# Reworked start-up of the 4096-cube fp16 matmul with bias and tanh: new contraction-index layout for the first eight k-tiles, TensorE transposes, three-part k split and load order

A Trainium2 kernel in Tile, reviewed for correctness before it was run.

## The reference

~~~python
import numpy as np
def setup_inputs():
    m, k, n = 4096, 4096, 4096
    return {
        "a": np.random.randn(m, k).astype(np.float32),
        "b": np.random.randn(k, n).astype(np.float32),
        "bias": np.random.randn(n).astype(np.float32),
    }
def reference(a: np.ndarray, b: np.ndarray, bias: np.ndarray) -> np.ndarray:
    return np.tanh(np.matmul(a, b) + bias)
import numpy as _np_drawn
_drawn = setup_inputs
def setup_inputs():
    _np_drawn.random.seed(43460892)
    return _drawn()
~~~

## The kernel before

This version passed the check below.

~~~python
from contextlib import ExitStack
import concourse.bass as bass
import concourse.tile as tile
from concourse import bass_utils, mybir
from concourse._compat import with_exitstack
from concourse.bass import ds, ts
P = 128
Q = 4
QP = 32
NB = 512
fp32 = mybir.dt.float32
fp16 = mybir.dt.float16
@with_exitstack
def kernel_body(
    ctx: ExitStack,
    tc: tile.TileContext,
    a: bass.AP,
    b: bass.AP,
    bias: bass.AP,
    out: bass.AP,
):
    nc = tc.nc
    M, K = a.shape
    K2, N = b.shape
    assert (M, K, K2, N) == (4096, 4096, 4096, 4096)
    KQ = K // Q
    KT = K // P
    MT = M // P
    NCW = 1024
    NC = N // NCW
    J = NCW // NB
    TB = 4
    G = 4
    KS = 8
    AN = 3
    WARM = 24
    singles = ctx.enter_context(tc.tile_pool(name="singles", bufs=1))
    bpool = ctx.enter_context(tc.tile_pool(name="bpool", bufs=2))
    anat = ctx.enter_context(tc.tile_pool(name="anat", bufs=AN))
    atp = ctx.enter_context(tc.tile_pool(name="atp", bufs=4))
    biasp = ctx.enter_context(tc.tile_pool(name="biasp", bufs=2))
    opool = ctx.enter_context(tc.tile_pool(name="opool", bufs=4))
    psum = ctx.enter_context(tc.tile_pool(name="psum", bufs=8, space=bass.MemoryType.PSUM))
    zeros = singles.tile([P, 2 * NB], fp16, name="zeros")
    nc.vector.memset(zeros, 0.0)
    warm_a = psum.tile([P, NB], fp32, name="ps")
    warm_b = psum.tile([P, NB], fp32, name="ps")
    def mm_held(ps, rhs):
        nc.tensor.add_instruction(
            mybir.InstMatmult(
                name=nc.get_next_instruction_name(),
                start_tensor_calc=True,
                stop_tensor_calc=True,
                tile_size=(P, P),
                tile_position=(0, 0),
                ldweights=False,
                ins=[
                    nc.tensor.lower_ap(rhs, opt=False),
                    nc.tensor.lower_ap(zeros[:, :P], opt=False, for_matmul_weights=True),
                ],
                outs=[nc.tensor.lower_ap(ps)],
            )
        )
    with tc.tile_critical():
        nc.tensor.ldweights(zeros[:, :P])
        for i in range(WARM):
            mm_held(warm_a if i % 2 else warm_b, zeros[:, :NB])
    ctx.enter_context(tc.manual_schedule())
    def new_b():
        return [
            bpool.tile([P, TB, NCW], fp16, name=f"b_{i}", tag=f"b_{i}") for i in range(KT // TB)
        ]
    def load_b(bt, n0, t0, nt, q):
        src = b[ds(q * KQ + t0 * QP, nt * QP), ds(n0, NCW)]
        nc.gpsimd.dma_start(
            out=bt[t0 // TB][ds(q * QP, QP), ds(t0 % TB, nt), :],
            in_=src.rearrange("(t p) n -> p t n", p=QP),
        )
    def load_a(m0, nmb, t0, nt):
        an = anat.tile([P, nmb, nt * QP], fp16, name="an")
        for q in range(Q):
            src = a[ds(m0, nmb * QP), ds(q * KQ + t0 * QP, nt * QP)]
            nc.gpsimd.dma_start(
                out=an[ds(q * QP, QP), :, :],
                in_=src.rearrange("(mb p) k -> p mb k", p=QP),
            )
        return an
    def transpose_a(at, an, mb0, t0, nt):
        nc.vector.transpose(
            at[:, ds(t0, nt), :].rearrange("P t (mb p) -> P mb t p", p=QP),
            an[:, ds(mb0, Q), :].rearrange("P mb (t k) -> P mb t k", k=QP),
        )
    def load_bias(bias_bc, n0):
        src = bias[ds(n0, NCW)]
        nc.gpsimd.dma_start(
            out=bias_bc,
            in_=bass.AP(tensor=src.tensor, offset=src.offset, ap=[[0, P], *src.ap]),
        )
    queue, live, staged = [], [0], {}
    def pump():
        while queue and (queue[0][0] is None or live[0] < AN):
            key, uses, load = queue.pop(0)
            made = load()
            if key is not None:
                live[0] += 1
                staged[key] = [made, uses]
    def want_a(key, uses, *where):
        queue.append((key, uses, lambda: load_a(*where)))
    def want(load):
        queue.append((None, 0, load))
    def turn(at, key, mb0, t0, nt):
        pump()
        transpose_a(at, staged[key][0], mb0, t0, nt)
        staged[key][1] -= 1
        if not staged[key][1]:
            live[0] -= 1
            pump()
    def mm(ps, at, bt, t, j, start, stop):
        nc.tensor.matmul(
            ps, at[:, t, :], bt[t // TB][:, t % TB, ts(j, NB)], start=start, stop=stop
        )
    def finish(ps, addend, mi, c0, w=NB, o_sb=None, pieces=1):
        if o_sb is None:
            o_sb = opool.tile([P, w], fp32, name="o_sb")
        w //= pieces
        for i in range(pieces):
            piece = ds(i * w, w)
            nc.vector.tensor_tensor(
                out=o_sb[:, piece], in0=ps[:, piece], in1=addend[:, piece], op=mybir.AluOpType.add
            )
            nc.scalar.activation(
                o_sb[:, piece], o_sb[:, piece], mybir.ActivationFunctionType.Tanh
            )
            nc.sync.dma_start(out=out[ds(mi * P, P), ds(c0 + i * w, w)], in_=o_sb[:, piece])
    b_cur = new_b()
    spill = [
        bpool.tile([P, 4, NB], fp32, name=f"spill_{i}", tag=f"b_{i}") for i in range(2 * G * J // 4)
    ]
    ats = [atp.tile([P, KT, P], fp16, name="at") for m in range(G)] + [
        bpool.tile([P, KT, P], fp16, name=f"atx_{m}", tag=f"b_{4 + m}") for m in range(G)
    ]
    def aside(m, j):
        return spill[(m * J + j) // 4][:, (m * J + j) % 4, :]
    def put_aside(ps, m, j):
        nc.vector.tensor_tensor(
            out=aside(m, j), in0=ps, in1=bias_bc[:, ts(j, NB)], op=mybir.AluOpType.add
        )
    def end(ps, m, j):
        finish(ps, aside(m, j), m, j * NB, o_sb=aside(m, j))
    def banks():
        return [[psum.tile([P, NB], fp32, name="ps") for j in range(J)] for m in range(G)]
    def load_b_all(t0, nt):
        for q in range(Q):
            load_b(b_cur, 0, t0, nt, q)
    def across(ps, ms, t0, nt, first):
        for t in range(t0, t0 + nt):
            for m in ms:
                for j in range(J):
                    mm(ps[m][j], ats[m], b_cur, t, j, t == first, False)
    def down(ps, t0, t1, done):
        for m in range(G):
            for j in range(J):
                for t in range(t0, t1):
                    mm(ps[m][j], ats[m], b_cur, t, j, False, t == t1 - 1)
                done(ps[m][j], m, j)
    def group1(t0, t1, done, before):
        for m in range(G, 2 * G):
            for j in range(J):
                ps = psum.tile([P, NB], fp32, name="ps")
                for t in range(t0, t1):
                    mm(ps, ats[m], b_cur, t, j, t == t0, t == t1 - 1)
                before(m, j)
                done(ps, m, j)
    TA = 8
    want_a("g0a", 2, 0, 2 * Q, 0, KS)
    want(lambda: load_b_all(0, 2))
    want_a("g0b", 2, 2 * P, 2 * Q, 0, KS)
    for t in range(2, KS, 2):
        want(lambda t=t: load_b_all(t, 2))
    bias_bc = biasp.tile([P, NCW], fp32, name="bias_bc")
    want(lambda: load_bias(bias_bc, 0))
    want_a("g1a", 2, 4 * P, 2 * Q, 0, KS)
    want_a("g1b", 2, 6 * P, 2 * Q, 0, KS)
    for t in range(KS, KT, TA):
        want_a(("g0", t), G, 0, G * Q, t, TA)
        for u in range(t, t + TA, TB):
            want(lambda u=u: load_b_all(u, TB))
    for m in range(G):
        want_a(("g1", m), 1, (G + m) * P, Q, KS, KT - KS)
    todo = [(c, mi) for c in range(NC) for mi in range(MT) if (c, mi) >= (0, 2 * G)]
    ps = banks()
    turn(ats[0], "g0a", 0, 0, KS)
    turn(ats[1], "g0a", Q, 0, KS)
    across(ps, (0, 1), 0, 2, 0)
    turn(ats[2], "g0b", 0, 0, KS)
    turn(ats[3], "g0b", Q, 0, KS)
    across(ps, (2, 3), 0, 2, 0)
    across(ps, range(G), 2, KS - 4, 0)
    def turn1(m):
        turn(ats[G + m], "g1a" if m < 2 else "g1b", (m % 2) * Q, 0, KS)
    def aside0(ps, m, j):
        put_aside(ps, m, j)
        if (m, j) == (1, 1):
            turn1(0)
    down(ps, KS - 2, KS, aside0)
    turn1(1)
    def turn0(t, m):
        turn(ats[m], ("g0", t), m * Q, t, TA)
    def before1(m, j):
        if m < 6 and j == 0:
            turn1(m - 2)
        if m == 6:
            turn0(KS, j)
        if m == 7:
            turn0(KS, 2 + j)
    group1(0, KS, put_aside, before1)
    ps = banks()
    for t in range(KS, KT, TA):
        if t > KS:
            for m in range(G):
                turn0(t, m)
        across(ps, range(G), t, TA - TB if t + TA == KT else TA, KS)
    def turn2(m):
        turn(ats[G + m], ("g1", m), 0, KS, KT - KS)
    def end0(ps, m, j):
        end(ps, m, j)
        if (m, j) == (1, 1):
            turn2(0)
    down(ps, KT - TB, KT, end0)
    ahead = 3
    at_q = []
    def want_row(i):
        want_a(i, 1, todo[i][1] * P, Q, 0, KT)
    def new_at(i):
        at = atp.tile([P, KT, P], fp16, name="at")
        turn(at, i, 0, 0, KT)
        at_q.append(at)
    for i in range(ahead):
        want_row(i)
    def before2(m, j):
        if j == 0 and m < 2 * G - 1:
            turn2(m + 1 - G)
        elif m == 2 * G - 1:
            new_at(j)
    group1(KS, KT, end, before2)
    bias_next = None
    for i, (c, mi) in enumerate(todo):
        if mi == 0:
            b_cur, bias_bc = b_next, bias_next
        if c + 1 < NC and mi == (2 * G if c == 0 else 0):
            b_next = new_b()
            left = [(s, q) for s in range(KT // TB) for q in range(Q)]
        if i + ahead < len(todo):
            want_row(i + ahead)
        for s, q in left[:2]:
            want(lambda s=s, q=q, c=c, bt=b_next: load_b(bt, (c + 1) * NCW, s * TB, TB, q))
        left = left[2:]
        if c + 1 < NC and mi == MT - 4:
            bias_next = biasp.tile([P, NCW], fp32, name="bias_bc")
            want(lambda c=c, bb=bias_next: load_bias(bb, (c + 1) * NCW))
        pump()
        if i + 2 < len(todo):
            new_at(i + 2)
        at = at_q.pop(0)
        for j in range(J):
            halves = 2 if i == len(todo) - 1 and j == J - 1 else 1
            w = NB // halves
            for h in range(halves):
                ps = psum.tile([P, w], fp32, name="ps")
                c0 = j * NB + h * w
                for t in range(KT):
                    nc.tensor.matmul(
                        ps,
                        at[:, t, :],
                        b_cur[t // TB][:, t % TB, ds(c0, w)],
                        start=t == 0,
                        stop=t == KT - 1,
                    )
                finish(ps, bias_bc[:, ds(c0, w)], mi, c * NCW + c0, w, pieces=halves)
_INS = ['a', 'b', 'bias']
_OUTS = [((4096, 4096), 'float32')]
def kernel(**inputs):
    import numpy as _np
    import concourse.bacc as _bacc
    import concourse.tile as _tile
    from concourse import mybir as _mybir
    from concourse.bass_utils import run_bass_kernel_spmd as _run
    nc = _bacc.Bacc("TRN2", target_bir_lowering=False, num_devices=1)
    arrays, args = {}, []
    for name in _INS:
        a = _np.ascontiguousarray(inputs[name])
        if a.dtype.kind in "iu":
            a = a.astype(_np.int64)
        arrays[f"in_{name}_dram"] = a
        args.append(nc.dram_tensor(f"in_{name}_dram", a.shape, _mybir.dt.from_np(a.dtype), kind="ExternalInput").ap())
    for i, (shape, dtype) in enumerate(_OUTS):
        dt = _mybir.dt.from_np(_np.dtype(dtype))
        args.append(nc.dram_tensor(f"out_{i}_dram", shape, dt, kind="ExternalOutput").ap())
    with _tile.TileContext(nc) as tc:
        kernel_body(tc, *args)
    r = _run(nc, [arrays], core_ids=[0])
    got = tuple(r.results[0][f"out_{i}_dram"] for i in range(len(_OUTS)))
    return got[0]
~~~

## The change

The change aims to start useful matmuls sooner. The first k-tiles of `a` arrive in natural layout and are transposed on TensorE against an identity. The first k-tile of `b` comes over the sync queue in fp32 and is cast on ScalarE. The low eight k-tiles take an interleaved index (four consecutive k per partition). The first eight row blocks are accumulated in three k ranges (0–8, 8–16, 16–32), with partial sums kept in spill tiles and the bias added there. The last output pieces leave on two DMA queues.

~~~diff
--- before.py
+++ after.py
@@ -22,9 +22,8 @@
     nc = tc.nc
     M, K = a.shape
     K2, N = b.shape
     assert (M, K, K2, N) == (4096, 4096, 4096, 4096)
-    KQ = K // Q
     KT = K // P
     MT = M // P
     NCW = 1024
     NC = N // NCW
@@ -32,68 +31,57 @@
     TB = 4
     G = 4
     KS = 8
     AN = 3
-    WARM = 24
+    BL = 4
+    KM = 16
+    WARM = 9
     singles = ctx.enter_context(tc.tile_pool(name="singles", bufs=1))
     bpool = ctx.enter_context(tc.tile_pool(name="bpool", bufs=2))
     anat = ctx.enter_context(tc.tile_pool(name="anat", bufs=AN))
     atp = ctx.enter_context(tc.tile_pool(name="atp", bufs=4))
     biasp = ctx.enter_context(tc.tile_pool(name="biasp", bufs=2))
     opool = ctx.enter_context(tc.tile_pool(name="opool", bufs=4))
     psum = ctx.enter_context(tc.tile_pool(name="psum", bufs=8, space=bass.MemoryType.PSUM))
-    zeros = singles.tile([P, 2 * NB], fp16, name="zeros")
-    nc.vector.memset(zeros, 0.0)
-    warm_a = psum.tile([P, NB], fp32, name="ps")
-    warm_b = psum.tile([P, NB], fp32, name="ps")
-    def mm_held(ps, rhs):
-        nc.tensor.add_instruction(
-            mybir.InstMatmult(
-                name=nc.get_next_instruction_name(),
-                start_tensor_calc=True,
-                stop_tensor_calc=True,
-                tile_size=(P, P),
-                tile_position=(0, 0),
-                ldweights=False,
-                ins=[
-                    nc.tensor.lower_ap(rhs, opt=False),
-                    nc.tensor.lower_ap(zeros[:, :P], opt=False, for_matmul_weights=True),
-                ],
-                outs=[nc.tensor.lower_ap(ps)],
-            )
-        )
-    with tc.tile_critical():
-        nc.tensor.ldweights(zeros[:, :P])
-        for i in range(WARM):
-            mm_held(warm_a if i % 2 else warm_b, zeros[:, :NB])
     ctx.enter_context(tc.manual_schedule())
     def new_b():
         return [
             bpool.tile([P, TB, NCW], fp16, name=f"b_{i}", tag=f"b_{i}") for i in range(KT // TB)
         ]
+    def load_b_low(queue, dst, n0, t0, nt):
+        src = b[ds(t0 // BL * BL * P, P * BL), ds(n0, NCW)].rearrange("(x t) n -> x t n", t=BL)
+        queue.dma_start(out=dst, in_=src[:, ds(t0 % BL, nt), :])
     def load_b(bt, n0, t0, nt, q):
-        src = b[ds(q * KQ + t0 * QP, nt * QP), ds(n0, NCW)]
+        src = b[ds(P * KS + (q * (KT - KS) + t0 - KS) * QP, nt * QP), ds(n0, NCW)]
         nc.gpsimd.dma_start(
             out=bt[t0 // TB][ds(q * QP, QP), ds(t0 % TB, nt), :],
             in_=src.rearrange("(t p) n -> p t n", p=QP),
         )
+    def split(t0, nt):
+        low = [(t, BL) for t in range(t0, min(t0 + nt, KS), BL)]
+        t = max(t0, KS)
+        return low + ([(t, t0 + nt - t)] if t0 + nt > t else [])
     def load_a(m0, nmb, t0, nt):
         an = anat.tile([P, nmb, nt * QP], fp16, name="an")
-        for q in range(Q):
-            src = a[ds(m0, nmb * QP), ds(q * KQ + t0 * QP, nt * QP)]
-            nc.gpsimd.dma_start(
-                out=an[ds(q * QP, QP), :, :],
-                in_=src.rearrange("(mb p) k -> p mb k", p=QP),
-            )
+        for t, n in split(t0, nt):
+            for q in (0, 2, 1, 3):
+                k = t * P + q * BL * QP if t < KS else P * KS + (q * (KT - KS) + t - KS) * QP
+                src = a[ds(m0, nmb * QP), ds(k, n * QP)]
+                nc.gpsimd.dma_start(
+                    out=an[ds(q * QP, QP), :, ds((t - t0) * QP, n * QP)],
+                    in_=src.rearrange("(mb p) k -> p mb k", p=QP),
+                )
         return an
     def transpose_a(at, an, mb0, t0, nt):
-        nc.vector.transpose(
-            at[:, ds(t0, nt), :].rearrange("P t (mb p) -> P mb t p", p=QP),
-            an[:, ds(mb0, Q), :].rearrange("P mb (t k) -> P mb t k", k=QP),
-        )
-    def load_bias(bias_bc, n0):
+        for t, n in split(t0, nt):
+            order = "P mb (k t) -> P mb t k" if t < KS else "P mb (t k) -> P mb t k"
+            nc.vector.transpose(
+                at[:, ds(t, n), :].rearrange("P t (mb p) -> P mb t p", p=QP),
+                an[:, ds(mb0, Q), ds((t - t0) * QP, n * QP)].rearrange(order, k=QP),
+            )
+    def load_bias(bias_bc, n0, queue):
         src = bias[ds(n0, NCW)]
-        nc.gpsimd.dma_start(
+        queue.dma_start(
             out=bias_bc,
             in_=bass.AP(tensor=src.tensor, offset=src.offset, ap=[[0, P], *src.ap]),
         )
     queue, live, staged = [], [0], {}
@@ -118,21 +106,21 @@
     def mm(ps, at, bt, t, j, start, stop):
         nc.tensor.matmul(
             ps, at[:, t, :], bt[t // TB][:, t % TB, ts(j, NB)], start=start, stop=stop
         )
-    def finish(ps, addend, mi, c0, w=NB, o_sb=None, pieces=1):
+    def finish(ps, addend, mi, c0, w=NB, o_sb=None, queues=(nc.sync,)):
         if o_sb is None:
-            o_sb = opool.tile([P, w], fp32, name="o_sb")
-        w //= pieces
-        for i in range(pieces):
+            o_sb = opool.tile([P, w], fp32, name="o_sb", tag="o_sb")
+        w //= len(queues)
+        for i, queue in enumerate(queues):
             piece = ds(i * w, w)
             nc.vector.tensor_tensor(
                 out=o_sb[:, piece], in0=ps[:, piece], in1=addend[:, piece], op=mybir.AluOpType.add
             )
             nc.scalar.activation(
                 o_sb[:, piece], o_sb[:, piece], mybir.ActivationFunctionType.Tanh
             )
-            nc.sync.dma_start(out=out[ds(mi * P, P), ds(c0 + i * w, w)], in_=o_sb[:, piece])
+            queue.dma_start(out=out[ds(mi * P, P), ds(c0 + i * w, w)], in_=o_sb[:, piece])
     b_cur = new_b()
     spill = [
         bpool.tile([P, 4, NB], fp32, name=f"spill_{i}", tag=f"b_{i}") for i in range(2 * G * J // 4)
     ]
@@ -141,25 +129,33 @@
     ]
     def aside(m, j):
         return spill[(m * J + j) // 4][:, (m * J + j) % 4, :]
     def put_aside(ps, m, j):
+        nc.scalar.copy(aside(m, j), ps)
+    def add_aside(ps, m, j):
         nc.vector.tensor_tensor(
-            out=aside(m, j), in0=ps, in1=bias_bc[:, ts(j, NB)], op=mybir.AluOpType.add
+            out=aside(m, j), in0=ps, in1=aside(m, j), op=mybir.AluOpType.add
+        )
+    def add_bias(m, j):
+        nc.vector.tensor_tensor(
+            out=aside(m, j), in0=aside(m, j), in1=bias_bc[:, ts(j, NB)], op=mybir.AluOpType.add
         )
     def end(ps, m, j):
         finish(ps, aside(m, j), m, j * NB, o_sb=aside(m, j))
     def banks():
         return [[psum.tile([P, NB], fp32, name="ps") for j in range(J)] for m in range(G)]
     def load_b_all(t0, nt):
-        for q in range(Q):
+        for q in (0, 2, 1, 3):
             load_b(b_cur, 0, t0, nt, q)
     def across(ps, ms, t0, nt, first):
         for t in range(t0, t0 + nt):
             for m in ms:
                 for j in range(J):
                     mm(ps[m][j], ats[m], b_cur, t, j, t == first, False)
-    def down(ps, t0, t1, done):
+    def down(ps, t0, t1, done, before=None):
         for m in range(G):
+            if before:
+                before(m)
             for j in range(J):
                 for t in range(t0, t1):
                     mm(ps[m][j], ats[m], b_cur, t, j, False, t == t1 - 1)
                 done(ps[m][j], m, j)
@@ -170,64 +166,117 @@
                 for t in range(t0, t1):
                     mm(ps, ats[m], b_cur, t, j, t == t0, t == t1 - 1)
                 before(m, j)
                 done(ps, m, j)
-    TA = 8
-    want_a("g0a", 2, 0, 2 * Q, 0, KS)
-    want(lambda: load_b_all(0, 2))
-    want_a("g0b", 2, 2 * P, 2 * Q, 0, KS)
-    for t in range(2, KS, 2):
-        want(lambda t=t: load_b_all(t, 2))
+    zeros = singles.tile([P, NB], fp16, name="zeros")
+    ident = singles.tile([P, P], fp16, name="ident")
+    nc.vector.memset(zeros, 0.0)
+    nc.vector.memset(ident, 1.0)
+    warm = psum.tile([P, NB], fp32, name="ps")
+    for i in range(WARM):
+        nc.tensor.matmul(warm, zeros[:, :P], zeros, start=i == 0, stop=i == WARM - 1)
+    raw_b = spill[3].rearrange("P (t x) n -> P t (x n)", t=2)[:, ds(0, 1), :]
+    load_b_low(nc.sync, raw_b, 0, 0, 1)
+    nc.scalar.copy(b_cur[0][:, 0, :], raw_b[:, 0, :])
+    def load_nat(m, blocks):
+        nat = opool.tile([P, blocks, P, BL], fp16, name="nat", tag="o_sb")
+        src = a[ds(m * P, P), ds(0, blocks * P * BL)]
+        nc.gpsimd.dma_start(
+            out=nat, in_=src.rearrange("m (u x t) -> m u x t", u=blocks, t=BL)
+        )
+        nats[m] = nat
+    def load_b_next():
+        t = b_done[0]
+        b_done[0] += 1
+        load_b_low(nc.gpsimd, b_cur[t // TB][:, ds(t % TB, 1), :], 0, t, 1)
+    def turn_nat(m, blocks, copy):
+        tp = psum.tile([P, blocks * BL, P], fp16, name="tp", tag="ps")
+        for t in range(blocks * BL):
+            nc.tensor.transpose(tp[:, t, :], nats[m][:, t // BL, :, t % BL], ident)
+        copy(ats[m][:, ds(0, blocks * BL), :], tp)
+    nats, b_done = {}, [1]
+    for m in range(G):
+        load_nat(m, 1)
+    nc.gpsimd.affine_select(
+        out=ident, in_=ident, compare_op=mybir.AluOpType.is_equal, fill=0.0,
+        base=0, pattern=[[-1, P]], channel_multiplier=1,
+    )
+    for i in range(2):
+        want(load_b_next)
+    want_a("g0a", G, 0, G * Q, BL, BL)
+    for i in range(4):
+        want(load_b_next)
+    pump()
+    ps = []
+    def row(m, t0, nt):
+        if len(ps) == m:
+            ps.append([psum.tile([P, NB], fp32, name="ps") for j in range(J)])
+        across(ps, (m,), t0, nt, 0)
+    turn_nat(0, 1, nc.vector.tensor_copy)
+    turn_nat(1, 1, nc.scalar.copy)
+    row(0, 0, 1)
+    turn_nat(2, 1, nc.vector.tensor_copy)
+    row(1, 0, 1)
+    turn_nat(3, 1, nc.scalar.copy)
+    row(2, 0, 1)
+    row(3, 0, 1)
+    across(ps, range(G), 1, BL - 1, 0)
+    want(lambda: load_nat(G, KS // BL))
+    want(load_b_next)
+    want_a("g1a", 3, 5 * P, 3 * Q, 0, KS)
+    want_a(("g0", KS), G, 0, G * Q, KS, KM - KS)
+    for u in range(KS, KM, TB):
+        want(lambda u=u: load_b_all(u, TB))
+    want_a("g1c", 2, 4 * P, 2 * Q, KS, KM - KS)
+    want_a("g1d", 2, 6 * P, 2 * Q, KS, KM - KS)
     bias_bc = biasp.tile([P, NCW], fp32, name="bias_bc")
-    want(lambda: load_bias(bias_bc, 0))
-    want_a("g1a", 2, 4 * P, 2 * Q, 0, KS)
-    want_a("g1b", 2, 6 * P, 2 * Q, 0, KS)
-    for t in range(KS, KT, TA):
-        want_a(("g0", t), G, 0, G * Q, t, TA)
-        for u in range(t, t + TA, TB):
+    want(lambda: load_bias(bias_bc, 0, nc.gpsimd))
+    SA = [(KM, 8), (KM + 8, 8)]
+    for t, nt in SA:
+        want_a(("g0", t), G, 0, G * Q, t, nt)
+        for u in range(t, t + nt, TB):
             want(lambda u=u: load_b_all(u, TB))
     for m in range(G):
-        want_a(("g1", m), 1, (G + m) * P, Q, KS, KT - KS)
+        want_a(("g1", m), 1, (G + m) * P, Q, KM, KT - KM)
     todo = [(c, mi) for c in range(NC) for mi in range(MT) if (c, mi) >= (0, 2 * G)]
-    ps = banks()
-    turn(ats[0], "g0a", 0, 0, KS)
-    turn(ats[1], "g0a", Q, 0, KS)
-    across(ps, (0, 1), 0, 2, 0)
-    turn(ats[2], "g0b", 0, 0, KS)
-    turn(ats[3], "g0b", Q, 0, KS)
-    across(ps, (2, 3), 0, 2, 0)
-    across(ps, range(G), 2, KS - 4, 0)
-    def turn1(m):
-        turn(ats[G + m], "g1a" if m < 2 else "g1b", (m % 2) * Q, 0, KS)
-    def aside0(ps, m, j):
-        put_aside(ps, m, j)
-        if (m, j) == (1, 1):
-            turn1(0)
-    down(ps, KS - 2, KS, aside0)
-    turn1(1)
-    def turn0(t, m):
-        turn(ats[m], ("g0", t), m * Q, t, TA)
+    for m in range(G):
+        turn(ats[m], "g0a", m * Q, BL, BL)
+    across(ps, range(G), BL, KS - 2 - BL, 0)
+    def before0(m):
+        if m == 2:
+            turn_nat(G, KS // BL, nc.vector.tensor_copy)
+    down(ps, KS - 2, KS, put_aside, before0)
+    def turn0(m, t, nt):
+        turn(ats[m], ("g0", t), m * Q, t, nt)
     def before1(m, j):
-        if m < 6 and j == 0:
-            turn1(m - 2)
-        if m == 6:
-            turn0(KS, j)
-        if m == 7:
-            turn0(KS, 2 + j)
+        if m == G and j == 0:
+            for i in range(3):
+                turn(ats[5 + i], "g1a", i * Q, 0, KS)
+            for i in range(G):
+                turn0(i, KS, KM - KS)
     group1(0, KS, put_aside, before1)
     ps = banks()
-    for t in range(KS, KT, TA):
-        if t > KS:
-            for m in range(G):
-                turn0(t, m)
-        across(ps, range(G), t, TA - TB if t + TA == KT else TA, KS)
+    for m in range(G):
+        turn(ats[G + m], "g1c" if m < 2 else "g1d", m % 2 * Q, KS, KM - KS)
+    across(ps, range(G), KS, KM - 2 - KS, KS)
+    down(ps, KM - 2, KM, add_aside)
+    def before2(m, j):
+        if m >= 2 * G - 2:
+            turn0(2 * (m - 6) + j, *SA[0])
+    group1(KS, KM, add_aside, before2)
+    ps = banks()
+    for i, (t, nt) in enumerate(SA):
+        for m in range(G):
+            if i:
+                turn0(m, t, nt)
+        for m in range(i * G, i * G + G):
+            for j in range(J):
+                add_bias(m, j)
+        across(ps, range(G), t, min(t + nt, KT - TB) - t, KM)
     def turn2(m):
-        turn(ats[G + m], ("g1", m), 0, KS, KT - KS)
-    def end0(ps, m, j):
-        end(ps, m, j)
-        if (m, j) == (1, 1):
-            turn2(0)
-    down(ps, KT - TB, KT, end0)
+        turn(ats[G + m], ("g1", m), 0, KM, KT - KM)
+    turn2(0)
+    down(ps, KT - TB, KT, end)
     ahead = 3
     at_q = []
     def want_row(i):
         want_a(i, 1, todo[i][1] * P, Q, 0, KT)
@@ -236,29 +285,35 @@
         turn(at, i, 0, 0, KT)
         at_q.append(at)
     for i in range(ahead):
         want_row(i)
-    def before2(m, j):
+    def before3(m, j):
         if j == 0 and m < 2 * G - 1:
             turn2(m + 1 - G)
         elif m == 2 * G - 1:
             new_at(j)
-    group1(KS, KT, end, before2)
+    group1(KM, KT, end, before3)
     bias_next = None
     for i, (c, mi) in enumerate(todo):
         if mi == 0:
             b_cur, bias_bc = b_next, bias_next
         if c + 1 < NC and mi == (2 * G if c == 0 else 0):
             b_next = new_b()
-            left = [(s, q) for s in range(KT // TB) for q in range(Q)]
+            left = [(s, None) for s in range(KS // TB)]
+            left += [(s, q) for s in range(KS // TB, KT // TB) for q in range(Q)]
         if i + ahead < len(todo):
             want_row(i + ahead)
         for s, q in left[:2]:
-            want(lambda s=s, q=q, c=c, bt=b_next: load_b(bt, (c + 1) * NCW, s * TB, TB, q))
+            if q is None:
+                want(lambda s=s, c=c, bt=b_next: load_b_low(
+                    nc.gpsimd, bt[s], (c + 1) * NCW, s * TB, TB))
+            else:
+                want(lambda s=s, q=q, c=c, bt=b_next: load_b(
+                    bt, (c + 1) * NCW, s * TB, TB, q))
         left = left[2:]
         if c + 1 < NC and mi == MT - 4:
             bias_next = biasp.tile([P, NCW], fp32, name="bias_bc")
-            want(lambda c=c, bb=bias_next: load_bias(bb, (c + 1) * NCW))
+            want(lambda c=c, bb=bias_next: load_bias(bb, (c + 1) * NCW, nc.gpsimd))
         pump()
         if i + 2 < len(todo):
             new_at(i + 2)
         at = at_q.pop(0)
@@ -275,9 +330,10 @@
                         b_cur[t // TB][:, t % TB, ds(c0, w)],
                         start=t == 0,
                         stop=t == KT - 1,
                     )
-                finish(ps, bias_bc[:, ds(c0, w)], mi, c * NCW + c0, w, pieces=halves)
+                queues = (nc.sync, nc.scalar) if halves > 1 else (nc.sync,)
+                finish(ps, bias_bc[:, ds(c0, w)], mi, c * NCW + c0, w, queues=queues)
 _INS = ['a', 'b', 'bias']
 _OUTS = [((4096, 4096), 'float32')]
 def kernel(**inputs):
     import numpy as _np
~~~

## The check

The check is the build for the chip, then a run in the instruction-level simulator with its race detector on. The run must end, and the outputs must be finite and agree with the reference within bounds. The ways it can end:

A. it passes
B. a data race: two accesses to the same memory (SBUF, PSUM or DRAM) that nothing orders, a PSUM bank conflict among them
C. a semaphore race: a wait that different increments can meet, or an increment or clear that is not ordered with a wait and can change what the wait sees
D. deadlock or hang: instructions wait on each other for ever, whether the build finds the cycle, the simulator stops, or the run times out
E. NaN or inf turns up in an output or on the way
F. wrong values: finite, but they differ from the reference by more than the check allows
G. a read of memory that was never written or still holds another tile's data, or an access out of bounds
H. the build refuses the kernel: no space, an operand or instruction that the hardware rules do not allow, or a check of the builder such as low-precision accumulation
I. the chip stops the program with an error

## The review, before the run

**Contraction layout (the main numerical risk).** Both operands must put the same k at (partition, t).
- Low `b`: `"(x t) n -> x t n"` within a 512-row block gives k = 512u + 4x + t%4.
- Low `a` through `load_a`: k starts at `t * P + q * BL * QP`, that is 512u + 128q. `"P mb (k t) -> P mb t k"` with k=32 then puts 512u + 128q + 4kk + tt on partition 32q+kk. With x = 32q+kk this is the same k.
- Low `a` through `load_nat`: `"m (u x t) -> m u x t"`, with `nats[m][:, t // BL, :, t % BL]` transposed, gives row x and the same k.
- High tiles: both sides use `P*KS + (q*(KT-KS)+t-KS)*QP`. That is 4·24·32 = 3072 indices above 1024, so all 4096 are covered once.

**`split`.** (0,32) gives (0,4), (4,4), (8,24). (4,4) gives one low piece, and (8,8) one high piece. The `an` column offsets agree in load and transpose, and all four quadrants are filled.

**First `b` tiles.** t=0 comes from `raw_b` and `nc.scalar.copy`. `load_b_next` runs 2+4+1 = 7 times, for t=1..7. `raw_b` borrows the first half of `spill[3]`. `put_aside` for m=6 overwrites it much later, on the same engine and with tracked dependencies.

**Identity.** `memset` to 1, then `affine_select` with `is_equal` and p − i keeps the diagonal and fills 0. TensorE reads it only through Tile's tracked write.

**PSUM.**
- `tp` is fp16 like its input: 1 KiB for one block, 2 KiB for two, so at most one bank. Each transpose writes 256 aligned bytes.
- Each transpose clears only written bits, not earlier data in the bank. The PSUM page of the Trainium skill calls packed transposes in one bank sound, because nothing accumulates.
- Every later accumulation group opens with `start`: t==0, t==KS or t==KM.
- First writes run warm, tp0, tp1, two `ps`, tp2, two `ps`, tp3, four `ps`. Warm and every `tp` have had their last access by then, so eight slots suffice.
- `turn_nat(G, ...)` at m==2 finds the four banks of m=0,1 already put aside.

**SBUF slots.**
- Tags b_0..b_3 hold `b_cur` and `spill`; b_4..b_7 hold `b_cur` and `atx`. Two slots each suffice until `b_next`, which is first written after the last `end` is emitted.
- `nat` shares `o_sb`: four tiles fill four slots. The fifth is pumped inside the first `turn`, after the transposes of nat 0..3.
- Total per partition: about 128 + 24 + 32 + 8 + 8 + 1.25 ≈ 201 KiB, under 208.

**Staging queue (AN=3).** live reaches 3 with g0a, g1a and g0/8. g0a's end admits g1c, g1a's end admits g1d, and g0/8's end admits g0/16. g1c's end admits g0/24, and g1d's end admits g1/0. The rest follow one for one. Each `turn` finds its key staged, and use counts 4, 3, 4, 2, 2, 4, 4, 1 match the calls. Each reuse waits only on instructions emitted earlier, so no cycle forms.

**Partial sums.** Each (m,j) gets `put_aside`, `add_aside`, one `add_bias` (m 0–3 at i=0, m 4–7 at i=1), then `end`. The third range covers 16–23, 24–27 and 28–31 for group 0, and 16–31 for group 1. `bias_bc` is emitted before the first `add_bias`. Each addition has at most one PSUM input.

**Main loop.** `left` has 2+24 = 26 entries at two per row, which fits in 24 rows. All casting DMAs are on gpsimd; the sync load is fp32 to fp32. The tail uses two 128-column pieces in each of its two halves, each piece with add, tanh and DMA in tracked order.

**Numerics.** Operands are rounded to fp16 as before, the identity transpose is exact, and sums stay fp32.

**Least trust.** The strided operands: the DVE transpose whose innermost input step is 4, and the TensorE transpose of a step-4 slice. Both are expressible (three free dims, small step), and no rule shown forbids them. A builder refusal there is the main remaining risk.

Chances: A 0.82, B 0.03, C 0.01, D 0.03, E 0.01, F 0.03, G 0.02, H 0.04, I 0.01.

Forecast: A

## The result

The version passed the check. It also gave the right result on a Trainium2 chip.

## An earlier try

An earlier version of this change deadlocked:

~~~text
DeadlockException: Deadlock detected!
Tile ps_144 (needed by I-210, InstMatmult from kernel.py::123) is waiting for a slot of tag 'ps' (without tag= or offset=, a tile's tag is its name) of pool 'psum' (bufs=6); all of that tag's slots are held by ps_138, ps_139, ps_140, ps_141, ps_142, ps_143.
Tile an_274 (needed by I-275, InstDMACopy from kernel.py::87) is waiting for a slot of tag 'an' (without tag= or offset=, a tile's tag is its name) of pool 'anat' (bufs=3); all of that tag's slots are held by an_173, an_180, an_195.
If the tiles on a line above must be live at the same time, raise bufs= for their tag or give some of them another tag.
  line 303, in kernel: with _tile.TileContext(nc) as tc:
~~~

From that version to this one:

~~~diff
--- before.py
+++ after.py
@@ -23,7 +23,6 @@
     M, K = a.shape
     K2, N = b.shape
     assert (M, K, K2, N) == (4096, 4096, 4096, 4096)
-    KQ = K // Q
     KT = K // P
     MT = M // P
     NCW = 1024
@@ -33,70 +32,55 @@
     G = 4
     KS = 8
     AN = 3
-    WARM = 24
+    BL = 4
+    KM = 16
+    WARM = 9
     singles = ctx.enter_context(tc.tile_pool(name="singles", bufs=1))
     bpool = ctx.enter_context(tc.tile_pool(name="bpool", bufs=2))
     anat = ctx.enter_context(tc.tile_pool(name="anat", bufs=AN))
     atp = ctx.enter_context(tc.tile_pool(name="atp", bufs=4))
     biasp = ctx.enter_context(tc.tile_pool(name="biasp", bufs=2))
     opool = ctx.enter_context(tc.tile_pool(name="opool", bufs=4))
-    warm_pool = ctx.enter_context(tc.tile_pool(name='wp', bufs=1, space=bass.MemoryType.PSUM))
-    psum = ctx.enter_context(tc.tile_pool(name="psum", bufs=6, space=bass.MemoryType.PSUM))
-    zeros = singles.tile([P, 2 * NB], fp16, name="zeros")
-    nc.vector.memset(zeros, 0.0)
-    warm_a = psum.tile([P, NB], fp32, name="ps")
-    warm_b = psum.tile([P, NB], fp32, name="ps")
-    wide = warm_pool.tile([P, 2 * NB], fp32, name='wide')
-    def mm_held(ps, rhs):
-        nc.tensor.add_instruction(
-            mybir.InstMatmult(
-                name=nc.get_next_instruction_name(),
-                start_tensor_calc=True,
-                stop_tensor_calc=True,
-                tile_size=(P, P),
-                tile_position=(0, 0),
-                ldweights=False,
-                ins=[
-                    nc.tensor.lower_ap(rhs, opt=False),
-                    nc.tensor.lower_ap(zeros[:, :P], opt=False, for_matmul_weights=True),
-                ],
-                outs=[nc.tensor.lower_ap(ps)],
-            )
-        )
-    with tc.tile_critical():
-        nc.tensor.ldweights(zeros[:, :P])
-        for i in range(WARM):
-            mm_held(warm_a if i % 2 else warm_b, zeros[:, :NB])
-        for i in range(4):
-            mm_held(wide, zeros)
+    psum = ctx.enter_context(tc.tile_pool(name="psum", bufs=8, space=bass.MemoryType.PSUM))
     ctx.enter_context(tc.manual_schedule())
     def new_b():
         return [
             bpool.tile([P, TB, NCW], fp16, name=f"b_{i}", tag=f"b_{i}") for i in range(KT // TB)
         ]
+    def load_b_low(queue, dst, n0, t0, nt):
+        src = b[ds(t0 // BL * BL * P, P * BL), ds(n0, NCW)].rearrange("(x t) n -> x t n", t=BL)
+        queue.dma_start(out=dst, in_=src[:, ds(t0 % BL, nt), :])
     def load_b(bt, n0, t0, nt, q):
-        src = b[ds(q * KQ + t0 * QP, nt * QP), ds(n0, NCW)]
+        src = b[ds(P * KS + (q * (KT - KS) + t0 - KS) * QP, nt * QP), ds(n0, NCW)]
         nc.gpsimd.dma_start(
             out=bt[t0 // TB][ds(q * QP, QP), ds(t0 % TB, nt), :],
             in_=src.rearrange("(t p) n -> p t n", p=QP),
         )
+    def split(t0, nt):
+        low = [(t, BL) for t in range(t0, min(t0 + nt, KS), BL)]
+        t = max(t0, KS)
+        return low + ([(t, t0 + nt - t)] if t0 + nt > t else [])
     def load_a(m0, nmb, t0, nt):
         an = anat.tile([P, nmb, nt * QP], fp16, name="an")
-        for q in range(Q):
-            src = a[ds(m0, nmb * QP), ds(q * KQ + t0 * QP, nt * QP)]
-            nc.gpsimd.dma_start(
-                out=an[ds(q * QP, QP), :, :],
-                in_=src.rearrange("(mb p) k -> p mb k", p=QP),
-            )
+        for t, n in split(t0, nt):
+            for q in (0, 2, 1, 3):
+                k = t * P + q * BL * QP if t < KS else P * KS + (q * (KT - KS) + t - KS) * QP
+                src = a[ds(m0, nmb * QP), ds(k, n * QP)]
+                nc.gpsimd.dma_start(
+                    out=an[ds(q * QP, QP), :, ds((t - t0) * QP, n * QP)],
+                    in_=src.rearrange("(mb p) k -> p mb k", p=QP),
+                )
         return an
     def transpose_a(at, an, mb0, t0, nt):
-        nc.vector.transpose(
-            at[:, ds(t0, nt), :].rearrange("P t (mb p) -> P mb t p", p=QP),
-            an[:, ds(mb0, Q), :].rearrange("P mb (t k) -> P mb t k", k=QP),
-        )
-    def load_bias(bias_bc, n0):
+        for t, n in split(t0, nt):
+            order = "P mb (k t) -> P mb t k" if t < KS else "P mb (t k) -> P mb t k"
+            nc.vector.transpose(
+                at[:, ds(t, n), :].rearrange("P t (mb p) -> P mb t p", p=QP),
+                an[:, ds(mb0, Q), ds((t - t0) * QP, n * QP)].rearrange(order, k=QP),
+            )
+    def load_bias(bias_bc, n0, queue):
         src = bias[ds(n0, NCW)]
-        nc.gpsimd.dma_start(
+        queue.dma_start(
             out=bias_bc,
             in_=bass.AP(tensor=src.tensor, offset=src.offset, ap=[[0, P], *src.ap]),
         )
@@ -123,11 +107,11 @@
         nc.tensor.matmul(
             ps, at[:, t, :], bt[t // TB][:, t % TB, ts(j, NB)], start=start, stop=stop
         )
-    def finish(ps, addend, mi, c0, w=NB, o_sb=None, pieces=1):
+    def finish(ps, addend, mi, c0, w=NB, o_sb=None, queues=(nc.sync,)):
         if o_sb is None:
-            o_sb = opool.tile([P, w], fp32, name="o_sb")
-        w //= pieces
-        for i in range(pieces):
+            o_sb = opool.tile([P, w], fp32, name="o_sb", tag="o_sb")
+        w //= len(queues)
+        for i, queue in enumerate(queues):
             piece = ds(i * w, w)
             nc.vector.tensor_tensor(
                 out=o_sb[:, piece], in0=ps[:, piece], in1=addend[:, piece], op=mybir.AluOpType.add
@@ -135,7 +119,7 @@
             nc.scalar.activation(
                 o_sb[:, piece], o_sb[:, piece], mybir.ActivationFunctionType.Tanh
             )
-            nc.sync.dma_start(out=out[ds(mi * P, P), ds(c0 + i * w, w)], in_=o_sb[:, piece])
+            queue.dma_start(out=out[ds(mi * P, P), ds(c0 + i * w, w)], in_=o_sb[:, piece])
     b_cur = new_b()
     spill = [
         bpool.tile([P, 4, NB], fp32, name=f"spill_{i}", tag=f"b_{i}") for i in range(2 * G * J // 4)
@@ -146,23 +130,31 @@
     def aside(m, j):
         return spill[(m * J + j) // 4][:, (m * J + j) % 4, :]
     def put_aside(ps, m, j):
+        nc.scalar.copy(aside(m, j), ps)
+    def add_aside(ps, m, j):
         nc.vector.tensor_tensor(
-            out=aside(m, j), in0=ps, in1=bias_bc[:, ts(j, NB)], op=mybir.AluOpType.add
+            out=aside(m, j), in0=ps, in1=aside(m, j), op=mybir.AluOpType.add
+        )
+    def add_bias(m, j):
+        nc.vector.tensor_tensor(
+            out=aside(m, j), in0=aside(m, j), in1=bias_bc[:, ts(j, NB)], op=mybir.AluOpType.add
         )
     def end(ps, m, j):
         finish(ps, aside(m, j), m, j * NB, o_sb=aside(m, j))
     def banks():
         return [[psum.tile([P, NB], fp32, name="ps") for j in range(J)] for m in range(G)]
     def load_b_all(t0, nt):
-        for q in range(Q):
+        for q in (0, 2, 1, 3):
             load_b(b_cur, 0, t0, nt, q)
     def across(ps, ms, t0, nt, first):
         for t in range(t0, t0 + nt):
             for m in ms:
                 for j in range(J):
                     mm(ps[m][j], ats[m], b_cur, t, j, t == first, False)
-    def down(ps, t0, t1, done):
+    def down(ps, t0, t1, done, before=None):
         for m in range(G):
+            if before:
+                before(m)
             for j in range(J):
                 for t in range(t0, t1):
                     mm(ps[m][j], ats[m], b_cur, t, j, False, t == t1 - 1)
@@ -175,62 +167,115 @@
                     mm(ps, ats[m], b_cur, t, j, t == t0, t == t1 - 1)
                 before(m, j)
                 done(ps, m, j)
-    TA = 8
-    want_a("g0a", 2, 0, 2 * Q, 0, KS)
-    want(lambda: load_b_all(0, 2))
-    want_a("g0b", 2, 2 * P, 2 * Q, 0, KS)
-    for t in range(2, KS, 2):
-        want(lambda t=t: load_b_all(t, 2))
+    zeros = singles.tile([P, NB], fp16, name="zeros")
+    ident = singles.tile([P, P], fp16, name="ident")
+    nc.vector.memset(zeros, 0.0)
+    nc.vector.memset(ident, 1.0)
+    warm = psum.tile([P, NB], fp32, name="ps")
+    for i in range(WARM):
+        nc.tensor.matmul(warm, zeros[:, :P], zeros, start=i == 0, stop=i == WARM - 1)
+    raw_b = spill[3].rearrange("P (t x) n -> P t (x n)", t=2)[:, ds(0, 1), :]
+    load_b_low(nc.sync, raw_b, 0, 0, 1)
+    nc.scalar.copy(b_cur[0][:, 0, :], raw_b[:, 0, :])
+    def load_nat(m, blocks):
+        nat = opool.tile([P, blocks, P, BL], fp16, name="nat", tag="o_sb")
+        src = a[ds(m * P, P), ds(0, blocks * P * BL)]
+        nc.gpsimd.dma_start(
+            out=nat, in_=src.rearrange("m (u x t) -> m u x t", u=blocks, t=BL)
+        )
+        nats[m] = nat
+    def load_b_next():
+        t = b_done[0]
+        b_done[0] += 1
+        load_b_low(nc.gpsimd, b_cur[t // TB][:, ds(t % TB, 1), :], 0, t, 1)
+    def turn_nat(m, blocks, copy):
+        tp = psum.tile([P, blocks * BL, P], fp16, name="tp", tag="ps")
+        for t in range(blocks * BL):
+            nc.tensor.transpose(tp[:, t, :], nats[m][:, t // BL, :, t % BL], ident)
+        copy(ats[m][:, ds(0, blocks * BL), :], tp)
+    nats, b_done = {}, [1]
+    for m in range(G):
+        load_nat(m, 1)
+    nc.gpsimd.affine_select(
+        out=ident, in_=ident, compare_op=mybir.AluOpType.is_equal, fill=0.0,
+        base=0, pattern=[[-1, P]], channel_multiplier=1,
+    )
+    for i in range(2):
+        want(load_b_next)
+    want_a("g0a", G, 0, G * Q, BL, BL)
+    for i in range(4):
+        want(load_b_next)
+    pump()
+    ps = []
+    def row(m, t0, nt):
+        if len(ps) == m:
+            ps.append([psum.tile([P, NB], fp32, name="ps") for j in range(J)])
+        across(ps, (m,), t0, nt, 0)
+    turn_nat(0, 1, nc.vector.tensor_copy)
+    turn_nat(1, 1, nc.scalar.copy)
+    row(0, 0, 1)
+    turn_nat(2, 1, nc.vector.tensor_copy)
+    row(1, 0, 1)
+    turn_nat(3, 1, nc.scalar.copy)
+    row(2, 0, 1)
+    row(3, 0, 1)
+    across(ps, range(G), 1, BL - 1, 0)
+    want(lambda: load_nat(G, KS // BL))
+    want(load_b_next)
+    want_a("g1a", 3, 5 * P, 3 * Q, 0, KS)
+    want_a(("g0", KS), G, 0, G * Q, KS, KM - KS)
+    for u in range(KS, KM, TB):
+        want(lambda u=u: load_b_all(u, TB))
+    want_a("g1c", 2, 4 * P, 2 * Q, KS, KM - KS)
+    want_a("g1d", 2, 6 * P, 2 * Q, KS, KM - KS)
     bias_bc = biasp.tile([P, NCW], fp32, name="bias_bc")
-    want(lambda: load_bias(bias_bc, 0))
-    want_a("g1a", 2, 4 * P, 2 * Q, 0, KS)
-    want_a("g1b", 2, 6 * P, 2 * Q, 0, KS)
-    for t in range(KS, KT, TA):
-        want_a(("g0", t), G, 0, G * Q, t, TA)
-        for u in range(t, t + TA, TB):
+    want(lambda: load_bias(bias_bc, 0, nc.gpsimd))
+    SA = [(KM, 8), (KM + 8, 8)]
+    for t, nt in SA:
+        want_a(("g0", t), G, 0, G * Q, t, nt)
+        for u in range(t, t + nt, TB):
             want(lambda u=u: load_b_all(u, TB))
     for m in range(G):
-        want_a(("g1", m), 1, (G + m) * P, Q, KS, KT - KS)
+        want_a(("g1", m), 1, (G + m) * P, Q, KM, KT - KM)
     todo = [(c, mi) for c in range(NC) for mi in range(MT) if (c, mi) >= (0, 2 * G)]
-    ps = banks()
-    turn(ats[0], "g0a", 0, 0, KS)
-    turn(ats[1], "g0a", Q, 0, KS)
-    across(ps, (0, 1), 0, 2, 0)
-    turn(ats[2], "g0b", 0, 0, KS)
-    turn(ats[3], "g0b", Q, 0, KS)
-    across(ps, (2, 3), 0, 2, 0)
-    across(ps, range(G), 2, KS - 4, 0)
-    def turn1(m):
-        turn(ats[G + m], "g1a" if m < 2 else "g1b", (m % 2) * Q, 0, KS)
-    def aside0(ps, m, j):
-        put_aside(ps, m, j)
-        if (m, j) == (1, 1):
-            turn1(0)
-    down(ps, KS - 2, KS, aside0)
-    turn1(1)
-    def turn0(t, m):
-        turn(ats[m], ("g0", t), m * Q, t, TA)
+    for m in range(G):
+        turn(ats[m], "g0a", m * Q, BL, BL)
+    across(ps, range(G), BL, KS - 2 - BL, 0)
+    def before0(m):
+        if m == 2:
+            turn_nat(G, KS // BL, nc.vector.tensor_copy)
+    down(ps, KS - 2, KS, put_aside, before0)
+    def turn0(m, t, nt):
+        turn(ats[m], ("g0", t), m * Q, t, nt)
     def before1(m, j):
-        if m < 6 and j == 0:
-            turn1(m - 2)
-        if m == 6:
-            turn0(KS, j)
-        if m == 7:
-            turn0(KS, 2 + j)
+        if m == G and j == 0:
+            for i in range(3):
+                turn(ats[5 + i], "g1a", i * Q, 0, KS)
+            for i in range(G):
+                turn0(i, KS, KM - KS)
     group1(0, KS, put_aside, before1)
     ps = banks()
-    for t in range(KS, KT, TA):
-        if t > KS:
-            for m in range(G):
-                turn0(t, m)
-        across(ps, range(G), t, TA - TB if t + TA == KT else TA, KS)
+    for m in range(G):
+        turn(ats[G + m], "g1c" if m < 2 else "g1d", m % 2 * Q, KS, KM - KS)
+    across(ps, range(G), KS, KM - 2 - KS, KS)
+    down(ps, KM - 2, KM, add_aside)
+    def before2(m, j):
+        if m >= 2 * G - 2:
+            turn0(2 * (m - 6) + j, *SA[0])
+    group1(KS, KM, add_aside, before2)
+    ps = banks()
+    for i, (t, nt) in enumerate(SA):
+        for m in range(G):
+            if i:
+                turn0(m, t, nt)
+        for m in range(i * G, i * G + G):
+            for j in range(J):
+                add_bias(m, j)
+        across(ps, range(G), t, min(t + nt, KT - TB) - t, KM)
     def turn2(m):
-        turn(ats[G + m], ("g1", m), 0, KS, KT - KS)
-    def end0(ps, m, j):
-        end(ps, m, j)
-        if (m, j) == (1, 1):
-            turn2(0)
-    down(ps, KT - TB, KT, end0)
+        turn(ats[G + m], ("g1", m), 0, KM, KT - KM)
+    turn2(0)
+    down(ps, KT - TB, KT, end)
     ahead = 3
     at_q = []
     def want_row(i):
@@ -241,27 +286,33 @@
         at_q.append(at)
     for i in range(ahead):
         want_row(i)
-    def before2(m, j):
+    def before3(m, j):
         if j == 0 and m < 2 * G - 1:
             turn2(m + 1 - G)
         elif m == 2 * G - 1:
             new_at(j)
-    group1(KS, KT, end, before2)
+    group1(KM, KT, end, before3)
     bias_next = None
     for i, (c, mi) in enumerate(todo):
         if mi == 0:
             b_cur, bias_bc = b_next, bias_next
         if c + 1 < NC and mi == (2 * G if c == 0 else 0):
             b_next = new_b()
-            left = [(s, q) for s in range(KT // TB) for q in range(Q)]
+            left = [(s, None) for s in range(KS // TB)]
+            left += [(s, q) for s in range(KS // TB, KT // TB) for q in range(Q)]
         if i + ahead < len(todo):
             want_row(i + ahead)
         for s, q in left[:2]:
-            want(lambda s=s, q=q, c=c, bt=b_next: load_b(bt, (c + 1) * NCW, s * TB, TB, q))
+            if q is None:
+                want(lambda s=s, c=c, bt=b_next: load_b_low(
+                    nc.gpsimd, bt[s], (c + 1) * NCW, s * TB, TB))
+            else:
+                want(lambda s=s, q=q, c=c, bt=b_next: load_b(
+                    bt, (c + 1) * NCW, s * TB, TB, q))
         left = left[2:]
         if c + 1 < NC and mi == MT - 4:
             bias_next = biasp.tile([P, NCW], fp32, name="bias_bc")
-            want(lambda c=c, bb=bias_next: load_bias(bb, (c + 1) * NCW))
+            want(lambda c=c, bb=bias_next: load_bias(bb, (c + 1) * NCW, nc.gpsimd))
         pump()
         if i + 2 < len(todo):
             new_at(i + 2)
@@ -280,7 +331,8 @@
                         start=t == 0,
                         stop=t == KT - 1,
                     )
-                finish(ps, bias_bc[:, ds(c0, w)], mi, c * NCW + c0, w, pieces=halves)
+                queues = (nc.sync, nc.scalar) if halves > 1 else (nc.sync,)
+                finish(ps, bias_bc[:, ds(c0, w)], mi, c * NCW + c0, w, queues=queues)
 _INS = ['a', 'b', 'bias']
 _OUTS = [((4096, 4096), 'float32')]
 def kernel(**inputs):
~~~

## Why

The earlier try shows which resource was critical: PSUM slots. It had `psum` with `bufs=6` and a separate two-bank pool, while `banks()` makes G·J = 8 tiles live together.

If tiles and instructions share one counter, in emission order, the printed numbers fall on exact places.
- `banks()` is ps_138 to ps_145.
- g1a, g1b and `("g0", 8)` are an_173, an_180 and an_195.
- The matmuls of `across(ps, (2, 3), 0, 2, 0)` begin at I-208, so I-210 is t=0, m=3, j=0. It is the first write of the seventh bank, ps_144.

The six holders, ps_138 to ps_143, are first written before I-210. Their last matmuls and readers stand after it, in `down(ps, KS - 2, KS, aside0)`; the first `put_aside` counts to I-250. I-210 therefore waits for instructions behind itself.

The second line follows from the first. an_274 is `("g0", 16)`, issued after `turn1(1)`. It needs a slot back from g1a, whose transposes (I-260, I-273) stand in code behind that `put_aside`. More `an` slots would not have removed the first wait.

This version has `bufs=8` and no second PSUM pool. The start-up writes 13 tiles of tag `ps`:
- warm, tp0, tp1, two `ps`, tp2 and two `ps` are eight tiles for the eight slots.
- tp3 reuses a dead slot.
- The last four `ps` need every slot that the first four do not hold, tp3's among them.

tp3's reader, `turn_nat(3, 1, nc.scalar.copy)`, is emitted before `row(2, 0, 1)`, so whichever of the last four takes its slot waits only on earlier code. With six slots `banks()` could not be held here either (not run). The later `tp` of `turn_nat(G, ...)` comes at `if m == 2:`, after four banks were put aside. A call at m == 0 would find all eight banks held (not run).

The `an` tiles hold because `pump` admits a keyed load only while `live[0] < AN`, and use counts match the turns: g0a 4, g1a 3, `("g0", KS)` 4, g1c and g1d 2 each. A count one too high would never give that key's share of `live` back, so one load fewer could be staged ahead; three such keys would stop `pump` at the next keyed load, and a later `staged[key]` would be missing (not run).

Values hold because both operands put the same k at (partition, t). For t < 8 that is k = 512·(t//4) + 4x + t%4. It is fixed by `"(x t) n -> x t n"` for `b`, and by `"m (u x t) -> m u x t"` and `"P mb (k t) -> P mb t k"` for `a`. For t ≥ 8 both sides start at `P * KS + (q * (KT - KS) + t - KS) * QP` (`t0` in place of `t` for `b`). Writing `(t k)` in the low branch would pair wrong k values and give finite wrong sums (not run).

The three k ranges add up because each group opens with start at t = 0, KS or KM. Each (m, j) then gets one `put_aside`, one `add_aside`, one `add_bias` and one `end`. `raw_b` occupies spill[3] slots 0 and 1, which are (6,0) and (6,1). `nc.scalar.copy(b_cur[0][:, 0, :], raw_b[:, 0, :])` reads it before `put_aside` overwrites it on the same engine.

The evidence does not show whether the change is faster. No run isolates any one of these places except the PSUM slot count: the earlier try still has the old start-up, and differs from the kernel before, which passed, in its PSUM pools and the four warm-up matmuls into `wide`.

## On a chip

The version also gave the right result on a Trainium2 chip, so what a simulator pass leaves open was answered for that run; nothing shown says how often it ran or how fast. By the Trainium skill's PSUM page, packed 2-byte transposes land correctly when every pair is an aligned word, and a matmul group does not add onto stale data when its first matmul clears the written-bits, as long as no other group is open in the same bank and quadrant. The code has unit-step 128-column `tp` slices, `start` on every group's first matmul, and one open group to a bank.

## The review in hindsight

The forecast was right. The deciding step was counting the `ps` tag tile by tile ("Warm and every `tp` have had their last access by then, so eight slots suffice"), with the admission chain of the `an` loads worked through key by key. The earlier try failed on the count of the same tag, with six slots and the old start-up. The k-index derivation, done for both operands and both paths to `a`, settled that the operands pair the same k.

One step could have been more explicit. "Each reuse waits only on instructions emitted earlier, so no cycle forms" stands under the staging queue; for PSUM the review says that every `tp` has had its last access by then, which is right. For the tightest reuse, one of the last four `ps` tiles taking tp3's slot, the proof is that `turn_nat(3, 1, nc.scalar.copy)` stands before `row(2, 0, 1)`. The review did not name that line.

The place given least trust, the step-4 transpose operands, turned out to be accepted by the build and correct.

## What to carry to other kernels

When a pool's `bufs` changes, or its PSUM space is shared with another pool, count the tiles of the tag that must be live together. Then, where `tc.manual_schedule()` fixes the order as it does here, check that each reused slot's last access is emitted before the new first write: eight live banks against six slots deadlocked here, eight slots passed. When a deadlock message lists two waits, place both in code order, since one may only be downstream of the other. When a contraction index is relabelled, write out k as a function of (partition, tile) for both operands and for every load path.
